# A change to a kernel

A Trainium2 kernel in Tile. Each change is traced through the code before it is run; then its result is given, and at the end why.

## The inputs

From the reference program:

~~~python
D_MODEL = 2048
BATCH = 1
SEQ = 256
DEPTH = 1
HEAD_DIM = 64
N_MIXERS = 4
GROUP_WIDTH = D_MODEL // N_MIXERS
N_HEADS = GROUP_WIDTH // HEAD_DIM
NSA_KV_HEADS = 2
NSA_GQA = N_HEADS // NSA_KV_HEADS
CMP_LEN = 32
CMP_STRIDE = 16
SLC_LEN = 64
SLC_TOP = 16
WINDOW = 512
FORCE_BONUS = 1.0e3
N_BUCKETS = 32
MAX_DISTANCE = 1024
CONV_W = 3
CHUNK = 128
Q_BLOCK = 128
D_FF = -(-8 * D_MODEL // (3 * 256)) * 256
NEG_INF = -1.0e30
A_Q_COLS = N_HEADS * HEAD_DIM
A_KV_COLS = 6 * NSA_KV_HEADS * HEAD_DIM
A_GATE_COLS = 3 * N_HEADS
B_COLS = 3 * GROUP_WIDTH
C_COLS = 2 * GROUP_WIDTH
D_COLS = 3 * GROUP_WIDTH
SPLIT_POINTS = (A_Q_COLS, A_Q_COLS + A_KV_COLS, A_Q_COLS + A_KV_COLS + A_GATE_COLS, A_Q_COLS + A_KV_COLS + A_GATE_COLS + B_COLS, A_Q_COLS + A_KV_COLS + A_GATE_COLS + B_COLS + C_COLS)
W_IN_COLS = SPLIT_POINTS[-1] + D_COLS
DEPTH_2 = 2
GRID_W = 64
N_MIXERS_2 = 2
BLOCK_Q = 128
ROPE_THETA = 10000.0
RMS_EPS = 1e-6
LN_EPS = 1e-5
A_HEADS = 16
A_KV_HEADS = 4
def setup_inputs(seed=0):
    out = dict(first_inputs(seed))
    for name, value in second_inputs(seed + 1).items():
        if name != "x":
            out[name + "_2"] = value
    return out
def setup_inputs(seed=0):
    import zlib
    import numpy as np
    out = dict(_drawn_inputs(seed))
    spreads = {}
    factors = {'q_gain': 4.786, 'k_gain': 4.59, 'attn_q_gain_2': 23.227, 'attn_k_gain_2': 25.2}
    for name, (base, spread) in spreads.items():
        noise = np.random.default_rng([zlib.crc32(name.encode()), seed]).standard_normal(out[name].shape)
        drawn = base * np.exp(spread * noise) if base else spread * noise
        out[name] = __import__('jax').numpy.asarray(drawn.astype(out[name].dtype))
    for name, factor in factors.items():
        out[name] = (out[name] * factor).astype(out[name].dtype)
    return out
~~~

## The kernel

This version passes the check below. Parts that the changes do not touch are left out, as marked.

~~~python
import math
from contextlib import ExitStack
import numpy as np
import concourse.bass as bass
import concourse.tile as tile
from concourse import mybir
F32 = mybir.dt.float32
F32R = mybir.dt.float32r
I32 = mybir.dt.int32
AF = mybir.ActivationFunctionType
OP = mybir.AluOpType
AX = mybir.AxisListType
PSUM = bass.MemoryType.PSUM
DRAM = bass.MemoryType.DRAM
P = 128
T = 256
D = 2048
KT = D // P
FF = 5632
HFF = FF // P // 2
NCMP = 15
NEG = -1.0e30
ALPHA = 4.0 ** 0.25
SA = 3
WFB = 4
LAG = 1
GT = [f"B{k}" for k in range(6, 16)] + [f"A{k}" for k in range(6)]
NT = [f"A{k}" for k in range(6, 16)] + [f"B{k}" for k in range(6)]
HEAD = [i + 4 * g for i in range(4) for g in range(2)]
ar = np.arange
def plan():
    allk = [ar(P) + P * k for k in range(KT)]
    J = []
    def job(stage, kind, rows, tiles, kc, tag):
        J.append(dict(stage=stage, kind=kind, rows=rows, tiles=tiles, kc=kc, tag=tag))
    w = "w_in"
    kv = lambda i, g: 512 + i * 128 + g * 64 + ar(64)
    cat = np.concatenate
    job("a", "T", allk, [(w, cat([kv(0, g), kv(1, g)])) for g in range(2)], 4, "kcvc")
    job("a", "N", allk, [(w, cat([HEAD[c] * 64 + ar(64) for c in range(8)]))], 2, "aq")
    kwg = cat([kv(2, 0), kv(2, 1), kv(4, 0), kv(4, 1)]
              + [1280 + ar(8) * 3 + j for j in range(3)])
    job("a", "N", allk, [(w, kwg)], 3, "ak")
    job("a", "N", allk, [(w, cat([kv(3, 0), kv(3, 1), kv(5, 0), kv(5, 1)]))], 4, "av")
    B0, C0, D0 = 1304, 2840, 3864
    def dqk(i):
        job("a", "T", allk, [(w, D0 + 128 * i + ar(P)), (w, D0 + 512 + 128 * i + ar(P))], 4, ("dqk", i))
    for i in range(4):
        dqk(i)
        J[-1]["raw"] = i == 1
    job("a", "N", allk, [(w, D0 + 1024 + ar(512))], 2, "dv")
    job("a", "N", allk, [(w, C0 + 512 + ar(512))], 2, "cv")
    job("a", "N", allk, [(w, C0 + ar(512))], 2, "cu")
    for i in range(4):
        job("a", "T", allk, [(w, B0 + 512 + 128 * i + ar(P)), (w, B0 + 1024 + 128 * i + ar(P))], 4, ("bch", i))
        if i % 2:
            job("a", "T", allk, [(w, B0 + 128 * j + ar(P)) for j in (i - 1, i)], 4, ("bb", i - 1))
    perm = mix_perm()
    mixk = [perm[P * k:P * k + P] for k in range(KT)]
    for m in range(4):
        job("b", "T", mixk, [("w_out", P * (4 * m + j) + ar(P)) for j in range(4)], 2, ("wo", m))
    def pair(ff):
        return [("w_ffn_gate", P * ff + ar(P)), ("w_ffn_up", P * ff + ar(P))]
    for h in range(2):
        f0 = h * HFF
        js = list(range(f0, f0 + HFF))
        if h == 0:
            job("c", "T", allk, pair(js[0]) + pair(js[1]), 2, ("gu", js[0], 2))
            js = js[2:]
        for f in js:
            job("c", "T", allk, pair(f), 4, ("gu", f, 1))
        rows = [P * (f0 + f) + ar(P) for f in range(HFF)]
        for m in range(4):
            job("c", "T", rows, [("w_ffn_down", P * (4 * m + j) + ar(P)) for j in range(4)], 2, ("dn", h, m))
    w = "attn_w_in_2"
    job("d", "N", allk, [(w, 2048 + ar(512)), (w, 2560 + ar(512))], 1, "kv")
    gt = lambda a: [(w, 3072 + P * j + ar(P)) for j in (a, a + 1)]
    qn = lambda j: job("d", "N", allk, [(w, 512 * j + ar(512))], 2, ("q", j))
    for q, gs in ((0, (0,)), (1, (2,)), (2, (4,)), (3, (6, 8, 10, 12, 14))):
        qn(q)
        for g in gs:
            job("d", "T", allk, gt(g), 4, ("g", g))
    for m in range(4):
        job("d", "T", allk, [("attn_w_out_2", P * (4 * m + j) + ar(P)) for j in range(4)], 2, ("ao", m))
    w = "ret_w_in_2"
    a64 = ar(64)
    def rt(base):
        return [(w, cat([base + a64, base + 128 + a64])), (w, cat([base + 64 + a64, base + 192 + a64]))]
    def rg(h):
        for j in (0, 2):
            job("e", "T", allk, [(w, 8192 + 512 * h + P * (j + z) + ar(P)) for z in range(2)], 4, ("rg", h, j))
    for h in range(8):
        if h == 0:
            job("e", "T", allk, rt(256 * h) + rt(2048 + 256 * h), 2, ("rqk", h, 0))
        else:
            job("e", "T", allk, rt(256 * h), 4, ("rqk", h, 0))
            job("e", "T", allk, rt(2048 + 256 * h), 4, ("rqk", h, 2))
        job("e", "N", allk, [(w, 4096 + 512 * h + ar(512))], 2, ("rv", h))
        if 1 <= h <= 6:
            rg(h - 1)
    rg(6)
    rg(7)
    rows = [P * k + ar(P) for k in range(32)]
    for m in range(4):
        job("e", "T", rows, [("ret_w_out_2", P * (4 * m + j) + ar(P)) for j in range(4)], 2, ("ro", m))
    return J
def mix_perm():
    a = np.concatenate([HEAD[c] * 64 + ar(64) for c in range(8)])
    return np.concatenate([a, 1536 + ar(512), 1024 + ar(512), 512 + ar(512)])
def units(jobs):
    off, out = {}, []
    for j in jobs:
        st = j["stage"]
        nc_ = sum(len(t[1]) for t in j["tiles"])
        K = len(j["rows"])
        sizes = [(min(j["kc"], K - c) * nc_, False) for c in range(0, K, j["kc"])]
        if j.get("raw"):
            sizes = [z for n in sizes for z in (n, (1024, True))]
        j["u0"] = len(out)
        for n, raw in sizes:
            assert n <= 1024
# ... lines 122 to 125 left out
def shape_consts():
# ... lines 127 to 153 left out
    def inv_freq(half):
        e = -(ar(0, half, 2).astype(np.float32)) / np.float32(half)
        return np.power(np.float32(10000.0), e).astype(np.float32)
# ... lines 157 to 160 left out
    sgn = np.tile(np.repeat([-1.0, 1.0], 32), 2).astype(one)
    lay = lambda a: a.reshape(2, P, 128).transpose(1, 0, 2).reshape(P, 256)
    c["acos"] = lay(np.cos(ang))
    c["asin"] = lay(np.sin(ang) * sgn)
# ... lines 165 to 172 left out
def pack_inputs(inp):
# ... lines 174 to 176 left out
    W = {"w_in": f["w_in"][0], "w_out": f["w_out"][0], "w_ffn_gate": f["w_ffn_gate"][0],
# ... lines 178 to 181 left out
    for j in jobs:
# ... lines 183 to 185 left out
        for name, cc in j["tiles"]:
# ... lines 187 to 197 left out
        K = len(j["rows"])
# ... lines 199 to 238 left out
    def __init__(self, period):
        self.tasks = []
        self.acc = 0.0
        self.period = period
    def add(self, gen):
        t = [gen, 1, True, None]
        self.tasks.append(t)
        return t
# ... lines 247 to 259 left out
    def adv(self, ns):
        self.acc += ns
        while self.acc >= self.period:
            self.acc -= self.period
            for t in list(self.tasks):
                t[1] -= 1
                if t[1] <= 0 and t[2] and not (t[3] is not None and t[3][2]):
                    self.step(t)
    def drain(self, *ts):
        for t in ts:
            while t[2]:
                self.step(t)
    def drain_all(self):
        while self.tasks:
            for q in list(self.tasks):
                if q[2]:
                    self.step(q)
class XS:
    def __init__(self, S, n=16):
        self.S, self.t, self.by = S, [None] * n, {}
    def __getitem__(self, k):
        while self.t[k] is None:
            self.S.step(self.by[k])
        return self.t[k]
def body(tc, a, out, stop=None, dbg=None):
    nc = tc.nc
    PE, ACT, V, G = nc.tensor, nc.scalar, nc.vector, nc.gpsimd
    jobs = plan()
    us, _ = units(jobs)
    jq = list(jobs)
    S = Sched(650.0)
    top = ExitStack()
    pc = top.enter_context(tc.tile_pool(name="pc", bufs=1))
    pw = top.enter_context(tc.tile_pool(name="pw", bufs=4))
    pxs = top.enter_context(tc.tile_pool(name="pxs", bufs=1))
    pst = top.enter_context(tc.tile_pool(name="pst", bufs=4, space=PSUM))
    psm = top.enter_context(tc.tile_pool(name="psm", bufs=4))
    top.enter_context(tc.manual_schedule())
    wf, wh, wl = {}, {}, {}
    pos = dict(ld=0, sp=0, lo=0, u=0)
    def load(to):
        while pos["ld"] < min(len(us), to):
            q = pos["ld"]
            st, o, n, raw = us[q]
            wf[q] = pw.tile([P, 1024], F32, name="wf", tag="wf", bufs=WFB)
            nc.sync.dma_start(wf[q][:, :n], a["w_" + st][o:o + P * n].rearrange("(p n) -> p n", p=P))
            pos["ld"] += 1
    def prefetch(to):
        to = min(len(us), to)
        while pos["sp"] < to:
            load(pos["sp"] + WFB)
            q = pos["sp"]
            st, o, n, raw = us[q]
            if not raw:
                wh[q] = pw.tile([P, 1024], F32R, name="wh", tag="wh", bufs=4)
                ACT.activation(wh[q][:, :n], wf[q][:, :n], AF.Copy)
            pos["sp"] += 1
        low(to - LAG)
    def low(to):
        while pos["lo"] < to:
            q = pos["lo"]
            st, o, n, raw = us[q]
            if not raw:
                wl[q] = pw.tile([P, 1024], F32R, name="wl", tag="wl", bufs=4)
                V.tensor_tensor(wl[q][:, :n], wf[q][:, :n], wh[q][:, :n].bitcast(F32), OP.subtract)
                del wf[q]
            pos["lo"] += 1
    def next_unit(hold=False):
        u = pos["u"]
        if not hold:
            prefetch(u + SA + 1 + any(us[q][3] for q in range(u, min(u + SA, len(us)))))
        low(u + 1)
        load(u + WFB + SA + 1)
        pos["u"] += 1
        if us[u][3]:
            return wf.pop(u), None
        return wh.pop(u), wl.pop(u)
    banks = dict(n=0, pools=[(pst, "st")] * 4)
    def st():
        p, tag = banks["pools"][banks["n"] % len(banks["pools"])]
        banks["n"] += 1
        return p.tile([P, 512], F32, name="st", tag=tag)
    def more_banks(pool, n):
        banks["pools"] = [(pst, "st")] * 4 + [(pool, f"sx{i}") for i in range(n)]
        banks["n"] = 0
    def job_T(j, xs, evac, tail=1, raw=None, one=False, ext=False):
        K, nt, kc = len(j["rows"]), len(j["tiles"]), j["kc"]
        ps = [st() for _ in range(nt)]
        nch = -(-K // kc)
        for c in range(nch - tail + 1):
            w, ks = {}, []
            for cc in range(c, nch if c == nch - tail else c + 1):
                k0 = cc * kc
                kn = min(kc, K - k0)
                h, l = next_unit(tail > 1 and cc == nch - 1)
                hv = h[:, :kn * nt * P].rearrange("p (k m) -> p k m", k=kn)
                lv = l[:, :kn * nt * P].rearrange("p (k m) -> p k m", k=kn)
                for k in range(kn):
                    ks.append(k0 + k)
                    w[k0 + k] = hv[:, k], lv[:, k]
            if c == nch - tail:
                order = [(m, k) for m in range(nt) for k in ks]
            else:
                order = [(m, k) for k in ks for m in range(nt)]
            rw = next_unit()[0] if raw else None
            for n, (m, kk) in enumerate(order):
                x = xs[kk]
                hv, lv = w[kk]
                if raw:
                    raw(rw, c, n)
                cs = slice(m * P, m * P + P)
                if ext:
                    PE.matmul(ps[m][:, :T + 4], hv[:, cs], x[:, :T + 4], start=kk == 0, stop=False)
                    PE.matmul(ps[m][:, :T], hv[:, cs], x[:, T + 4:], start=False, stop=False)
                    PE.matmul(ps[m][:, :T + 2], lv[:, cs], x[:, :T + 2], start=False, stop=kk == K - 1)
                    if kk == K - 1:
                        evac(m, ps[m])
                    S.adv(340)
                    continue
                if one:
                    PE.matmul(ps[m][:, :T], hv[:, cs], x[:, :T], start=kk == 0, stop=False)
                    PE.matmul(ps[m][:, :T], hv[:, cs], x[:, T:], start=False, stop=False)
                else:
                    PE.matmul(ps[m], hv[:, cs], x, start=kk == 0, stop=False)
                PE.matmul(ps[m][:, :T], lv[:, cs], x[:, :T], start=False, stop=kk == K - 1)
                if kk == K - 1:
                    evac(m, ps[m])
                S.adv(325)
    def job_N(j, xs, evac):
        K, kc = len(j["rows"]), j["kc"]
        ns = [len(t[1]) for t in j["tiles"]]
        tot = sum(ns)
        ps = [[st() for _ in range(2)] for _ in ns]
        for k0 in range(0, K, kc):
            kn = min(kc, K - k0)
            h, l = next_unit()
            for k in range(kn):
                kk = k0 + k
                x = xs[kk]
                o = k * tot
                for m, n in enumerate(ns):
                    for tt in range(2):
                        xh = x[:, tt * P:tt * P + P]
                        xl = x[:, T + tt * P:T + tt * P + P]
                        p = ps[m][tt][:, :n]
                        PE.matmul(p, xh, h[:, o:o + n], start=kk == 0, stop=False)
                        PE.matmul(p, xh, l[:, o:o + n], start=False, stop=False)
                        PE.matmul(p, xl, h[:, o:o + n], start=False, stop=kk == K - 1)
                        if kk == K - 1:
                            evac(m, tt, ps[m][tt])
                        S.adv(650 * n / 512)
                    o += n
    def take():
        return jq.pop(0)
    def small(w=1, dt=F32):
        return psm.tile([P, w], dt, name="sm", tag=f"sm{w}", bufs=10 if w <= 2 else 4)
    def rsqrt(dst, src, mul, add, w, np_=P):
        t = small(w)[:np_]
        if mul is None:
            v = src
        else:
            v = small(w)[:np_]
            V.tensor_scalar(v, src, mul, add, OP.mult, OP.add)
        V.tensor_scalar(dst.bitcast(I32), v.bitcast(I32), -0.5, float(0x5F3759DF), OP.mult, OP.add)
        for _ in range(3):
            V.tensor_tensor(t, dst, v, OP.mult)
            V.scalar_tensor_tensor(t, t, -0.5, dst, OP.mult, OP.mult)
            V.scalar_tensor_tensor(dst, t, 1.5, dst, OP.add, OP.mult)
    def newx(n, k):
        return xtile(f"{n}{k}", F32R)
    def xtile(t, dt):
        if t in GT:
            return pxs.tile([P, 516], dt, name="x" + t[0], tag="x" + t)[:, :512]
        return pxs.tile([P, 512], dt, name="x" + t[0], tag="x" + t)
    def newg(k):
        return pxs.tile([P, 516], F32R, name="xg", tag="x" + GT[k])
    def split(x, src, g=None):
        if g is None:
            ACT.activation(x[:, :T], src, AF.Copy)
            yield 1
            V.tensor_tensor(x[:, T:], src, x[:, :T].bitcast(F32), OP.subtract)
        else:
            ACT.activation(x[:, :T], src, AF.Copy, scale=g)
            yield 1
            V.scalar_tensor_tensor(x[:, T:], src, g, x[:, :T].bitcast(F32), OP.mult, OP.subtract)
    def put(xs, n, k, src, g=None):
        def gen():
            x = newx(n, k)
            yield from split(x, src, g)
            xs.t[k] = x
        xs.by[k] = S.add(gen())
    def run(gen):
        for _ in gen:
            pass
    def col_sums(pp, tag, tiles):
        pcs = pp.tile([P, 512], F32, name="pcs", tag=tag)
        z = 0
        for t in tiles:
            for tt in range(2):
                PE.matmul(pcs[:, z:z + 1], t[:, tt * P:tt * P + P], ones[:, 0:1], start=True, stop=True)
                z += 1
        return pcs
    def rms_rows(pp, tag, ss, n, rc, dg, dst):
        ps = col_sums(pp, tag, [ss])
        yield 1
        rsqrt(rc, ps[:, :2], 1.0 / n, 1e-6, 2)
        for z in range(2):
            V.tensor_scalar(dg[:, z * P:z * P + P], ident, rc[:, z:z + 1], None, OP.mult)
        yield 5
        pb = pp.tile([P, 512], F32, name="pb", tag=tag)
        PE.matmul(pb[:, :T], ones, dg, start=True, stop=True)
        ACT.activation(dst, pb[:, :T], AF.Copy)
    NVEC = 7 * 16 + 2 + 12 + 8 + 16
    vec = pc.tile([P, NVEC], F32, name="vec")
    ident = pc.tile([P, P], F32, name="ident")
    ones = pc.tile([P, P], F32, name="ones")
    lgd = pc.tile([P, 16], F32, name="lgd")
    V.memset(ones, 1.0)
    deps = pc.tile([P, 1], F32, name="deps")
# ... lines 479 to 484 left out
    dexp = vec[:, 134:150]
    xA, xB = XS(S), XS(S)
    p12, p1 = ExitStack(), ExitStack()
    q1 = p12.enter_context(tc.tile_pool(name="q1", bufs=1))
    pm = p1.enter_context(tc.tile_pool(name="pm", bufs=1, space=PSUM))
    pd = p1.enter_context(tc.tile_pool(name="pd", bufs=1, space=DRAM))
    s2 = lambda name, shape=(P, 512), dt=F32: q1.tile(list(shape), dt, name=name, tag="s2", bufs=30)
    s1 = lambda name, shape=(P, T): q1.tile(list(shape), F32, name=name, tag="s1", bufs=12)
    mA = lambda: pm.tile([P, 512], F32, name="mA", tag="mA", bufs=2)
    mB = lambda: pm.tile([P, 512], F32, name="mB", tag="mB", bufs=1)
    def load_x(order):
        r = []
        for z in range(8):
            t = s2("xr", (P, 2, T))
            nc.sync.dma_start(t, a["xT"][z])
            r += [t[:, 0], t[:, 1]]
            order(z)
        return r
    ACT.dma_start(vec, a["vecs"])
    load(1)
    xr = load_x(lambda z: load((z + 1) // 2 + 1))
    G.dma_start(ident, a["ident"])
    NC1 = 128 * 3 + 8 + 2 + 30
    c1 = q1.tile([P, NC1], F32, name="c1")
    G.dma_start(c1, a["c1"])
    v1 = q1.tile([P, 96], F32, name="v1")
# ... lines 511 to 514 left out
    nones = q1.tile([P, P], F32, name="nones")
    V.memset(nones, -1.0)
    R1 = q1.tile([P, T], F32, name="R1")
    R1c = q1.tile([P, 2], F32, name="R1c")
    prefetch(1)
    for k in range(16):
        x = newx("A", k)
        run(split(x, xr[k], g1[:, k:k + 1]))
        xA.t[k] = x
        if k % 4 == 3 and k < 12:
            prefetch(k // 4 + 2)
# ... lines 526 to 541 left out
    def bias_task():
# ... lines 543 to 552 left out
        d0 = pd.tile([8, 512], F32, name="d0")
        G.dma_start(d0, rb[:8, :])
        yield 7
        dr = pd.tile([P, 8 * 512], F32, name="dr")
        s0 = d0[:]
        G.dma_start(dr, bass.AP(tensor=s0.tensor, offset=s0.offset, ap=[[0, P], [1, 8 * 512]]))
# ... lines 559 to 567 left out
    def ev_sum(p, mk=s1):
        t = mk("evt")
        ACT.activation(t, p[:, T:], AF.Copy)
        s = mk("evs")
        V.tensor_tensor(s, p[:, :T], t, OP.add)
        return s
    def ev_nat(L, n, nm, mk):
        def f(m, tt, p):
            S.drain(tN1)
            L[tt] = mk(nm)
            ACT.activation(L[tt][:, :n], p[:, :n], AF.Copy, scale=R1c[:, tt:tt + 1])
        return f
    zT = s2("zT", (P, 2, T))
    zb = q1.tile([P, 2, NCMP, 32], F32, name="zb")
    zs = {}
    def ev_kcvc(m, p):
        zs[m] = ev_sum(p)
        if m:
            S.add(zb_task())
    def zb_task():
        yield tN1
        for g in range(2):
            G.tensor_tensor(zT[:, g, :], zs[g], R1, OP.mult)
        for g in range(2):
            base = zT[:, g, :]
            ov = bass.AP(tensor=base.tensor, offset=base.offset, ap=[base.ap[0], [16, NCMP], [1, 32]])
            G.tensor_tensor(zb[:, g], ov, posc[:, None, :].to_broadcast([P, NCMP, 32]), OP.add)
# ... lines 595 to 599 left out
    def gelu2(x, w, mk, e=G):
        q = mk("gq")[:, :w]
        e.tensor_tensor(q, x, x, OP.mult)
        yield 1
        V.tensor_scalar(q, q, 0.044715, 1.0, OP.mult, OP.add)
        yield 1
        e.tensor_tensor(q, q, x, OP.mult)
        yield 5
        ACT.activation(q, q, AF.Tanh, scale=math.sqrt(2.0 / math.pi))
        yield 2
        V.scalar_tensor_tensor(q, q, 1.0, x, OP.add, OP.mult)
        return q
# ... lines 612 to 643 left out
    def task_A():
# ... lines 645 to 678 left out
        for tt in range(2):
# ... lines 680 to 713 left out
            po = pm.tile([P, 512], F32, name="mO", tag="mO", bufs=1)
# ... lines 715 to 717 left out
            W = P * nkt
# ... lines 719 to 770 left out
    gate = [pc.tile([P, 24], F32, name=f"gate{tt}") for tt in range(2)]
    gq8 = pc.tile([P, 1], F32, name="gq8")
# ... lines 773 to 807 left out
    def ev_dqk(i):
        def f(m, p):
            s = ev_sum(p)
            G.tensor_tensor(dqk[m][i // 2][:, i % 2, :], s, R1, OP.mult)
        return f
    job_T(take(), xA, ev_dqk(0))
    ph = mB()
    def cmp(w, c, n):
        PE.matmul(ph[:, :30], w[:, n * P:n * P + P], zb[:, :, :, 8 * c + n], start=c + n == 0, stop=c == 3 and n == 7)
    job_T(take(), xA, ev_dqk(1), raw=cmp)
# ... lines 818 to 842 left out
        def post(pt, lb, dview):
            V.tensor_tensor(lb, lb, pt, OP.add)
            yield 1
            ACT.activation(lb, lb, AF.Exp)
            yield 1
            d = dview(lb)
            G.tensor_tensor(d, d, mlt[:, None, :].to_broadcast([P, d.shape[1], P]), OP.mult)
# ... lines 850 to 852 left out
        pend = None
# ... lines 854 to 899 left out
    def sg_task():
        yield 10
        for z in range(2):
            G.tensor_tensor(sg[z], sg[z], tril[:, None, :].to_broadcast([P, 4, P]), OP.mult)
# ... lines 904 to 928 left out
    bacc = q1.tile([P, T], F32, name="bacc")
    R1q = q1.tile([P, T], F32, name="R1q")
# ... lines 931 to 933 left out
    def by_task(i, c, h):
        zp = q1.tile([P, T + 2], F32, name="zp", tag="zp", bufs=1)
# ... lines 936 to 947 left out
    def ev_bch(i):
        def f(m, p):
            bch[m] = ev_sum(p)
            if m == 1:
                tBy[i] = S.add(by_task(i, bch[0], bch[1]))
        return f
    def ev_bb(i0):
        def f(m, p):
            i = i0 + m
            s = ev_sum(p)
            S.drain(tBy[i])
            last = i == 3
            r = braw[i // 2][:, i % 2, :]
            e = V if last else G
            e.tensor_tensor(r, s, zy[i], OP.mult)
            if nb[0] == 0:
                e.tensor_tensor(bacc, r, r, OP.mult)
            else:
                q = s1("bq")
                e.tensor_tensor(q, r, r, OP.mult)
                e.tensor_tensor(bacc, bacc, q, OP.add)
            nb[0] += 1
# ... lines 970 to 989 left out
        xB.by[k] = (tA, tD, tC)[k // 4]
    for k in range(12, 16):
        xB.by[k] = tB
    acc2 = q1.tile([P, T], F32, name="acc2")
    def sq_acc(k):
        if k == 0:
            G.tensor_tensor(acc2, xr[k], xr[k], OP.mult)
        else:
            q = s1("accq")
            ACT.activation(q, xr[k], AF.Square)
            G.tensor_tensor(acc2, acc2, q, OP.add)
    def ev_wo(mm):
        def f(m, p):
            k = 4 * mm + m
            V.tensor_tensor(xr[k], p[:, :T], xr[k], OP.add)
            V.tensor_tensor(xr[k], p[:, T:], xr[k], OP.add)
            def gen():
                yield 1
                x = newx("A", k)
                yield from split(x, xr[k], g2[:, k:k + 1])
                xA2.t[k] = x
                yield 3
                sq_acc(k)
            xA2.by[k] = S.add(gen())
        return f
    xA2 = XS(S)
    if dbg is not None and "mix" in dbg:
        for k in range(16):
            dump_t = q1.tile([P, 512], F32, name="dmp", tag="dmp", bufs=1)
# ... lines 1019 to 1027 left out
    xr = load_x(lambda z: None)
# ... lines 1029 to 1032 left out
    pm = p2.enter_context(tc.tile_pool(name="pm2", bufs=1, space=PSUM))
# ... lines 1034 to 1047 left out
    R2 = q1.tile([P, T], F32, name="R2")
    def norm2():
        for k in range(16):
            yield xA2.by[k]
        yield 2
        yield from rms_rows(pm, "m", acc2, D, small(2), t1("dg"), R2)
# ... lines 1054 to 1056 left out
        def f(m, p):
            S.drain(tN2)
            s = ev_sum(p, t1)
            j = f0 + m // 2 - h * HFF
            def gate():
                G.tensor_tensor(s, s, R2, OP.mult)
                yield 2
                ACT.activation(s, s, AF.Silu)
                yield 1
                G.tensor_tensor(s, s, R2, OP.mult)
            def up(tg, gs):
                yield 1
                yield tg
                V.tensor_tensor(s, s, gs, OP.mult)
                x = s2("act", (P, 512), F32R)
                yield 1
                yield from split(x, s)
                act.t[j] = x
            if m % 2 == 0:
                sg[0] = (S.add(gate()), s)
            else:
                act.by[j] = S.add(up(*sg[0]))
        return f
    def ev_dn(h, mm):
        def f(m, p):
            k = 4 * mm + m
            V.tensor_tensor(xr[k], p[:, :T], xr[k], OP.add)
            V.tensor_tensor(xr[k], p[:, T:], xr[k], OP.add)
            if h:
                put(x2, "B", k, xr[k])
        return f
# ... lines 1088 to 1138 left out
    class LN:
        tag = "m"
        NS = 4
        def __init__(self, pool, x, pair, done=None):
            self.base = pool
            t = lambda n: pool.tile([P, T], F32, name=n, tag=n)
            self.c, self.s, self.q = t("lnc"), t("lns"), t("lnq")
            self.x, self.pair, self.done = x, pair, done
            self.tpre = S.add(self.pre())
        def pools(self, pool, pp):
            self.pool, self.pp = pool, pp
        def pre(self):
            for k in range(16):
# ... lines 1152 to 1156 left out
                if k % 2:
                    t = self.base.tile([P, T], F32, name="lnt", tag="lnt", bufs=3)
# ... lines 1159 to 1163 left out
        def begin(self):
            self.task = S.add(self.shift())
        def shift(self):
            yield 5
            pb = self.pp.tile([P, 512], F32, name="lp", tag=self.tag)
# ... lines 1169 to 1179 left out
        def add(self, k):
            if k >= self.NS:
                S.add(self.stat(k))
            elif k == 0:
                G.tensor_copy(self.c, xr[k])
            else:
                G.tensor_tensor(self.c, self.c, xr[k], OP.add)
        def head(self):
            self.ps = self.pp.tile([P, 512], F32, name="pcs", tag=self.tag)
            for tt in range(2):
                PE.matmul(self.ps[:, 2 + tt:3 + tt], ones, deps, start=tt == 0, stop=False,
                          skip_group_check=True)
        def stat(self, k):
# ... lines 1193 to 1196 left out
            elif k < 14 or self.done:
                sq = self.base.tile([P, T], F32, name="lnt", tag="lnt", bufs=3)
# ... lines 1199 to 1209 left out
            else:
                sq = self.pool.tile([P, T], F32, name="lnu", tag=f"lnu{k}")
# ... lines 1212 to 1217 left out
        def sums(self, s, q, last):
            for z, t in ((0, s), (2, q)):
                for tt in range(2):
                    PE.matmul(self.ps[:, z + tt:z + tt + 1], t[:, tt * P:tt * P + P], ones[:, 0:1],
                              start=False, stop=last, skip_group_check=True)
        def finish(self):
# ... lines 1224 to 1231 left out
            dg = self.pool.tile([P, 512], F32, name="lndg", tag="lndg")
            rm = self.pool.tile([P, T], F32, name="lnrm", tag="lnrm")
            pb = self.pp.tile([P, 512], F32, name="lpb", tag=self.tag + "b")
# ... lines 1235 to 1247 left out
            pn = self.pp.tile([P, 512], F32, name="lpn", tag=self.tag)
            PE.matmul(pn[:, :T], ones, dg[:, T:], start=True, stop=True)
            self.rm = pb[:, :T], rm, pn[:, :T]
    def ev_res(ln, mm):
        def f(m, p):
            k = 4 * mm + m
            S.drain(ln.tpre)
            if k >= ln.NS:
                S.drain(ln.task)
            V.tensor_tensor(xr[k], p[:, :T], xr[k], OP.add)
            if mm < 3 or ln.done:
                V.tensor_tensor(xr[k], p[:, T:], xr[k], OP.add)
            ln.add(k)
        return f
    p3l, p3 = ExitStack(), ExitStack()
    pln = p3l.enter_context(tc.tile_pool(name="pln", bufs=1))
    q3 = p3.enter_context(tc.tile_pool(name="q3", bufs=1))
    pm = p3.enter_context(tc.tile_pool(name="pm3", bufs=1, space=PSUM))
    more_banks(pm, 0)
    w2 = lambda name, shape=(P, 512), dt=F32: q3.tile(list(shape), dt, name=name, tag="w2", bufs=13)
    w1 = lambda name: q3.tile([P, T], F32, name=name, tag="w1", bufs=6)
    mT = lambda: pm.tile([P, 512], F32, name="mT", tag="mT", bufs=1)
    mS = lambda: pm.tile([P, 512], F32, name="mS", tag="mS", bufs=1)
    mP = lambda: pm.tile([P, 512], F32, name="mP", tag="mP", bufs=1)
    mO = lambda: pm.tile([P, 512], F32, name="mO", tag="mO", bufs=1)
    cs = w2("cs", (P, 2, 2, P))
# ... lines 1274 to 1276 left out
    rope = q3.tile([P, 4, 2, P], F32, name="rope")
    for z in range(4):
        G.tensor_tensor(rope[:, z], cs[:, z % 2], gr[:, z:z + 1, :].to_broadcast([P, 2, P]), OP.mult)
    kTh = q3.tile([P, 4, T], F32R, name="kTh")
    kTl = q3.tile([P, 4, T], F32R, name="kTl")
    vh = q3.tile([P, 2, 512], F32R, name="vh")
    vl = q3.tile([P, 2, 512], F32R, name="vl")
    raw = {}
    def ev_kv(m, tt, p):
        if m == 0:
            raw[("k", tt)] = w2("kraw")
            ACT.activation(raw[("k", tt)], p, AF.Copy)
        else:
            ACT.activation(vh[:, tt], p, AF.Copy)
            V.tensor_tensor(vl[:, tt], p, vh[:, tt].bitcast(F32), OP.subtract)
    def ev_q(j):
        def f(m, tt, p):
            raw[(j, tt)] = w2("qraw")
            ACT.activation(raw[(j, tt)], p, AF.Copy)
        return f
# ... lines 1297 to 1333 left out
    def og_task(h, o):
        s = sl.pop(h)
        V.scalar_tensor_tensor(s, o, 0.5, s, OP.mult, OP.mult)
        x = newx("A", h)
        yield 10
        yield from split(x, s)
        og.t[h] = x
    osb = {}
    def heads():
        s1_, s2_ = {}, {}
        for n in range(18):
# ... lines 1345 to 1366 left out
            if n < 16:
# ... lines 1368 to 1371 left out
                for tt in range(2):
                    o = slice(tt * P, tt * P + P)
                    PE.matmul(pv[:, tt], qh[:, m, o], kTh[:, j], start=True, stop=False)
                    PE.matmul(pv[:, tt], qh[:, m, o], kTl[:, j], start=False, stop=False)
                    PE.matmul(pv[:, tt], ql[:, m, o], kTh[:, j], start=False, stop=True)
            if pt is not None:
                ph_, pl_ = w2("ph", (P, 2, T), F32R), w2("pl", (P, 2, T), F32R)
# ... lines 1379 to 1384 left out
            if pt is not None:
                V.tensor_tensor(pl_, pv1, ph_.bitcast(F32), OP.subtract)
                s2_[n - 1] = (ph_, pl_)
            yield 1
# ... lines 1389 to 1407 left out
    def ev_g(j0):
        def f(m, p):
            h = j0 + m
            t = w1("evt")
            ACT.activation(t, p[:, T:], AF.Copy)
            s = q3.tile([P, T], F32, name="sl", tag="sl", bufs=8)
            V.tensor_tensor(s, p[:, :T], t, OP.add)
            def gen():
                yield 2
                ACT.activation(t, s, AF.Tanh, scale=0.5)
                yield 8
                V.scalar_tensor_tensor(s, t, 1.0, s, OP.add, OP.mult)
                sl[h] = s
                if h in osb:
                    yield from og_task(h, osb.pop(h))
                else:
                    og.by[h] = tH
            og.by[h] = S.add(gen())
        return f
    job_N(take(), x2, ev_kv)
    tK = S.add(qk_task("k", 1, kTh, kTl, None, True))
    tH = None
    while jq[0]["tag"][0] in ("q", "g"):
        j = take()
        if j["tag"][0] == "q":
            z = j["tag"][1]
            job_N(j, x2, ev_q(z))
            S.drain(tK)
            qT3[z] = (q3.tile([P, 4, T], F32R, name="qh", tag="qh", bufs=2),
                      q3.tile([P, 4, T], F32R, name="ql", tag="ql", bufs=2),
                      q3.tile([P, 4, 2], F32, name="rs", tag="rs", bufs=2))
            tQ[z] = S.add(qk_task(z, 0, *qT3[z], False))
            if z == 0:
                tH = S.add(heads())
        else:
            job_T(j, x2, ev_g(j["tag"][1]))
    def pair0(k):
        if k in (0, 14):
            return pln.tile([P, 512], F32, name="xr", tag=f"xr{k}")
        return pxs.tile([P, 512], F32, name="xr", tag=f"xB{k // 2 - 1}")
    xg, x3 = XS(S), XS(S)
    def gain(k):
        if k >= 10:
            yield 4
        x = newg(k)
        g = lng[0][:, k:k + 1]
        ACT.activation(x[:, :T], xr[k], AF.Copy, scale=g)
        G.tensor_copy(x[:, T:T + 4], cgb[:, k])
        yield 2
        V.scalar_tensor_tensor(x[:, T + 4:], xr[k], g, x[:, :T].bitcast(F32), OP.mult, OP.subtract)
        xg.t[k] = x
    def gain_by(k):
        xg.by[k] = S.add(gain(k))
        if k == 15:
            tap.append(S.add(norm0()))
            tap.append(S.add(apply0()))
        yield 1
    ln0 = LN(pln, x2, pair0, gain_by)
    job_T(take(), og, ev_res(ln0, 0), 2)
    S.drain_all()
    p3.close()
    p3 = ExitStack()
    q3 = p3.enter_context(tc.tile_pool(name="q3b", bufs=1))
    pm = p3.enter_context(tc.tile_pool(name="pm3b", bufs=1, space=PSUM))
    more_banks(pm, 2)
    ln0.pools(q3, pm)
    cgb = q3.tile([P, 16, 4], F32R, name="cgb")
    for z, v in enumerate((lng[0], lnb[0])):
        ACT.activation(cgb[:, :, z], v, AF.Copy)
        V.tensor_tensor(cgb[:, :, 2 + z], v, cgb[:, :, z].bitcast(F32), OP.subtract)
    tap = []
    def norm0():
        yield 4
        ln0.head()
        ln0.sums(ln0.s, ln0.q, True)
        yield 1
        yield from ln0.finish()
    def apply0():
        yield tap[0]
        rm = ln0.rm
        for z in range(2):
            G.tensor_tensor(xr[z], xr[z], rm[1], OP.mult)
        pend = []
        for k in range(16):
            if k + 2 < 16:
                G.tensor_tensor(xr[k + 2], xr[k + 2], rm[1], OP.mult)
            V.tensor_tensor(xr[k], xr[k], rm[2], OP.add)
            x = xtile(NT[k], F32R)
            y = q3.tile([P, T], F32, name="lny", tag="lny", bufs=4)
            g, o = lng[0][:, k:k + 1], lnb[0][:, k:k + 1]
            ACT.activation(x[:, :T], xr[k], AF.Identity, scale=g, bias=o)
            if k % 3 == 1:
                V.tensor_scalar(y, xr[k], g, o, OP.mult, OP.add)
            else:
                ACT.activation(y, xr[k], AF.Identity, scale=g, bias=o)
            pend.append((k, x, y))
            while len(pend) > (0 if k == 15 else 1):
                kk, px, py = pend.pop(0)
                (G if kk % 3 == 1 else V).tensor_tensor(px[:, T:], py, px[:, :T].bitcast(F32), OP.subtract)
                x3.t[kk] = px
            yield 1 + (k % 3 > 0)
    ln0.begin()
    for mm in range(1, 4):
        job_T(take(), og, ev_res(ln0, mm), 2)
    while len(xg.by) < 16:
        for t in list(S.tasks):
            S.step(t)
    for k in range(16):
        x3.by[k] = tap[1]
# ... lines 1517 to 1519 left out
    if stop == "x3":
        p3.close()
        p3l.close()
        top.close()
        return
    qkr, vhl, onT = {}, {}, {}
    spare = [0]
    def xa_tile(name, shape=(P, 512)):
        spare[0] += 1
        t = xtile(GT[spare[0] % 16], F32)
        return t[:, :shape[1]] if len(shape) == 2 else t.rearrange("p (a t) -> p a t", a=shape[1])
    def ev_first(m, p):
        w, s = m // 2, m % 2
        if s == 0:
            qkr[(0, w)] = xa_tile("qkr", (P, 2, T))
        S.drain(tap[0])
        gb = small(2)
        V.tensor_reduce(gb, p[:, T:T + 4].rearrange("p (a b) -> p b a", a=2), AX.X, OP.add)
        q = qkr[(0, w)][:, s]
        V.tensor_tensor(q, p[:, :T], ln0.rm[1], OP.mult)
        V.scalar_tensor_tensor(q, ln0.rm[2], gb[:, 0:1], q, OP.mult, OP.add)
        ACT.activation(q, q, AF.Identity, bias=gb[:, 1:2])
    def ev_rqk(h, m0, mk):
        def f(m, p):
            w, s = (m + m0) // 2, (m + m0) % 2
            if s == 0:
                qkr[(h, w)] = mk("qkr", (P, 2, T))
            t = mk("evt")[:, :T]
            ACT.activation(t, p[:, T:], AF.Copy)
            V.tensor_tensor(qkr[(h, w)][:, s], p[:, :T], t, OP.add)
        return f
    job_T(take(), xg, ev_first, ext=True)
    more_banks(pm, 0)
    p4o, p4 = ExitStack(), ExitStack()
    def phase4():
        nonlocal pog, q4, pm, m1, m2, rc_, rsn
        S.drain_all()
        p3.close()
        p3l.close()
        pog = p4o.enter_context(tc.tile_pool(name="pog", bufs=1))
        q4 = p4.enter_context(tc.tile_pool(name="q4", bufs=1))
        pm = p4.enter_context(tc.tile_pool(name="pm4", bufs=1, space=PSUM))
        c4 = q4.tile([P, 512 + 512 + T + 512], F32, name="c4")
        G.dma_start(c4, a["c4"])
        m1, m2 = c4[:, 0:512], c4[:, 512:1024]
        rc_, rsn = c4[:, 1024:1280], c4[:, 1280:1792]
        tRo[0] = S.add(task_rope(0))
    pog = q4 = m1 = m2 = rc_ = rsn = None
    r2 = lambda name, shape=(P, 512), dt=F32: q4.tile(list(shape), dt, name=name, tag="r2", bufs=12)
    r1 = lambda name: q4.tile([P, T], F32, name=name, tag="r1", bufs=5)
    og = XS(S, 32)
    def newog(k):
        if k < 16:
            return xtile(GT[k], F32R)
        return pog.tile([P, 512], F32R, name="og", tag=f"og{k}")
    def ev_rv(h):
        def f(m, tt, p):
            if (h, tt) == (0, 0):
                phase4()
            if tt == 0:
                vhl[h] = (q4.tile([P, 2, 512], F32R, name="vh", tag="vh", bufs=1),
                          q4.tile([P, 2, 512], F32R, name="vl", tag="vl", bufs=1))
            hi, lo = vhl[h]
            ACT.activation(hi[:, tt], p, AF.Copy)
            V.tensor_tensor(lo[:, tt], p, hi[:, tt].bitcast(F32), OP.subtract)
        return f
    def ev_rg(h, j):
        def f(m, p):
            jj = j + m
            t, s = r1("evt"), r1("gs")
            ACT.activation(t, p[:, T:], AF.Copy)
            V.tensor_tensor(s, p[:, :T], t, OP.add)
            def gen():
                yield 2
                ACT.activation(t, s, AF.Tanh, scale=0.5)
                yield 2
                V.scalar_tensor_tensor(s, t, 1.0, s, OP.add, OP.mult)
                yield tR[h]
                V.scalar_tensor_tensor(s, onT[h][:, jj], 0.5, s, OP.mult, OP.mult)
                x = newog(4 * h + jj)
                yield 3
                yield from split(x, s)
                og.t[4 * h + jj] = x
            og.by[4 * h + jj] = S.add(gen())
        return f
    rq = {}
    def task_rope(h):
        if h == 0:
            yield 8
        xs_ = [qkr.pop((h, w)) for w in range(2)]
        ms = []
        for x in xs_:
            m = r2("rm", (P, 2, T))
            G.tensor_tensor(m, x[:, ::-1], rsn.rearrange("p (a t) -> p a t", a=2), OP.mult)
            V.tensor_tensor(x, x, rc_[:, None, :].to_broadcast([P, 2, T]), OP.mult)
            ms.append(m)
            yield 1
        dm = q4.tile([P, 2, T], F32, name="dm", tag="dm", bufs=1)
        df = dm.rearrange("p a t -> p (a t)")
        V.tensor_scalar(df, m1, lgd[:, h:h + 1], None, OP.mult)
        V.scalar_tensor_tensor(df, m2, lgd[:, 8 + h:9 + h], df, OP.mult, OP.add)
        yield 1
        V.tensor_tensor(xs_[0], xs_[0], ms[0], OP.add)
        ACT.activation(df, df, AF.Exp)
        yield 2
        res = [(r2("rh", (P, 2, T), F32R), r2("rl", (P, 2, T), F32R)) for _ in range(2)]
        V.tensor_tensor(xs_[1], xs_[1], ms[1], OP.add)
        ACT.activation(res[0][0], xs_[0], AF.Copy)
        yield 1
        V.tensor_tensor(res[0][1], xs_[0], res[0][0].bitcast(F32), OP.subtract)
        ACT.activation(res[1][0], xs_[1], AF.Copy)
        yield 2
        V.tensor_tensor(res[1][1], xs_[1], res[1][0].bitcast(F32), OP.subtract)
        yield 8
        (qh, ql), (kh, kl) = res
        ps = pm.tile([P, 512], F32, name="mS", tag="mS", bufs=1)
        pv = ps.rearrange("p (a t) -> p a t", a=2)
        for st_ in range(2):
            i = 0
            o = slice(st_ * P, st_ * P + P)
            for jj in range(2):
                for l, r in ((kh, qh), (kh, ql), (kl, qh)):
                    PE.matmul(pv[:, st_], l[:, jj, o], r[:, jj], start=i == 0, stop=i == 5)
                    i += 1
            yield 1
        ph_, pl_ = r2("ph", (P, 2, T), F32R), r2("pl", (P, 2, T), F32R)
        V.scalar_tensor_tensor(dm, pv, 0.0625, dm, OP.mult, OP.mult)
        yield 1
        ACT.activation(ph_, dm, AF.Copy)
        yield 1
        V.tensor_tensor(pl_, dm, ph_.bitcast(F32), OP.subtract)
        rq[h] = (ph_, pl_)
        yield 1
    def task_pv(h):
        yield 2
        yield tRo[h]
        ph_, pl_ = rq.pop(h)
        vh_, vl_ = vhl.pop(h)
        onT[h] = q4.tile([P, 4, T], F32, name="onT", tag="onT", bufs=2)
        on, pos_ = [], []
        mv, r = small(4), small(2)
        yield 2
        for tt in range(2):
            po = pm.tile([P, 512], F32, name="mO", tag="mO", bufs=2)
# ... lines 1664 to 1676 left out
        for tt in range(2):
            x = r2("on")
            V.tensor_scalar(x, pos_[tt], mv[:, 2 * tt:2 * tt + 1], r[:, tt:tt + 1], OP.subtract, OP.mult)
            on.append(x)
        yield 10
        for tt in range(2):
            pt = pm.tile([P, 512], F32, name="mT", tag="mT", bufs=1)
# ... lines 1684 to 1687 left out
            yield 5
    tRo, tR = {}, {}
    while jq[0]["tag"][0] != "ro":
        j = take()
        tg = j["tag"]
        h = tg[1]
        if tg[0] == "rqk":
            job_T(j, x3, ev_rqk(h, tg[2], lambda n, shape=None: r2(n, shape) if shape else r1(n)))
            if tg[2]:
                tRo[h] = S.add(task_rope(h))
# ... lines 1698 to 1704 left out
    q5 = p4o.enter_context(tc.tile_pool(name="q5", bufs=1))
    pm = p4o.enter_context(tc.tile_pool(name="pm5", bufs=1, space=PSUM))
    more_banks(pm, 2)
    ln1 = LN(q5, x3, lambda k: q5.tile([P, 512], F32, name="xr", tag=f"yr{k}"))
    ln1.pools(q5, pm)
    for mm in range(4):
        job_T(take(), og, ev_res(ln1, mm), 2, one=mm == 3)
# ... lines 1712 to 1723 left out
        ACT.activation(xr[k], xr[k], AF.Identity, scale=lng[1][:, k:k + 1], bias=lnb[1][:, k:k + 1])
# ... lines 1725 to 1727 left out
_NAMES = ["x", "w_in", "w_out", "norm_mix", "norm_ffn", "q_gain", "k_gain", "cmp_pos", "cmp_w1", "cmp_w2",
# ... lines 1729 to 1731 left out
def kernel(**inputs):
    import concourse.bacc as bacc
    from concourse.bass_utils import run_bass_kernel_spmd
    arrays = pack_inputs({k: inputs[k] for k in _NAMES})
    nc = bacc.Bacc("TRN2", target_bir_lowering=False, num_devices=1)
    aps = {k: nc.dram_tensor(f"in_{k}", v.shape, mybir.dt.from_np(v.dtype), kind="ExternalInput").ap()
           for k, v in arrays.items()}
    out = nc.dram_tensor("out_0_dram", (D, T), F32, kind="ExternalOutput").ap()
    with tile.TileContext(nc) as tc:
        body(tc, aps, out)
    r = run_bass_kernel_spmd(nc, [{f"in_{k}": v for k, v in arrays.items()}], core_ids=[0])
    return np.ascontiguousarray(r.results[0]["out_0_dram"].T)[None]
~~~

## The check

Each version is built for the chip and then run in the instruction-level simulator with its race detector on. The run must end, and the outputs must be finite and agree with the reference within bounds. A version can fail by a data race, a semaphore race, a deadlock, NaN or inf, wrong values, a read of memory that it has not written, or a refusal by the build. The simulator fills memory that was never written with NaN and refuses most reads of bytes that still belong to an earlier tile. Tile gives a tile its slot at its first write; tiles of one tag take their slots in the order in which the code first writes them, while other ready work may be reordered; a deadlock over slots is found when the kernel is built. The race detector takes semaphore waits and drains, with what follows from them, as order. Queue order serves between TensorE's matmuls and transposes, except in the row-tile case below; on another engine it does not order a compute instruction's write after an earlier compute instruction's read, whatever the distance. It also counts as data races, when nothing orders them, two engines on one PSUM bank and 32-partition quadrant, reads included; two matmuls from different row tiles of one tiling mode into one bank and quadrant; and two Pool instructions in which different Q7 cores both read or both write the same 16 partitions, the cores being counted from each operand's start partition. A wait on an engine's compute instruction covers its earlier compute instructions. Most reads of SBUF or PSUM bytes last written under another tensor's name are refused, padding included.

## Change 1, to the kernel above

~~~diff
--- before.py
+++ after.py
@@ -24,8 +24,6 @@
 SA = 3
 WFB = 4
 LAG = 1
-GT = [f"B{k}" for k in range(6, 16)] + [f"A{k}" for k in range(6)]
-NT = [f"A{k}" for k in range(6, 16)] + [f"B{k}" for k in range(6)]
 HEAD = [i + 4 * g for i in range(4) for g in range(2)]
 ar = np.arange
 def plan():
@@ -93,8 +91,11 @@
         if h == 0:
             job("e", "T", allk, rt(256 * h) + rt(2048 + 256 * h), 2, ("rqk", h, 0))
         else:
-            job("e", "T", allk, rt(256 * h), 4, ("rqk", h, 0))
+            if h > 1:
+                job("e", "T", allk, rt(256 * h), 4, ("rqk", h, 0))
             job("e", "T", allk, rt(2048 + 256 * h), 4, ("rqk", h, 2))
+        if h == 0:
+            job("e", "T", allk, rt(256), 4, ("rqk", 1, 0))
         job("e", "N", allk, [(w, 4096 + 512 * h + ar(512))], 2, ("rv", h))
         if 1 <= h <= 6:
             rg(h - 1)
@@ -370,7 +371,7 @@
                 cs = slice(m * P, m * P + P)
                 if ext:
                     PE.matmul(ps[m][:, :T + 4], hv[:, cs], x[:, :T + 4], start=kk == 0, stop=False)
-                    PE.matmul(ps[m][:, :T], hv[:, cs], x[:, T + 4:], start=False, stop=False)
+                    PE.matmul(ps[m][:, :T], hv[:, cs], x[:, T + 4:2 * T + 4], start=False, stop=False)
                     PE.matmul(ps[m][:, :T + 2], lv[:, cs], x[:, :T + 2], start=False, stop=kk == K - 1)
                     if kk == K - 1:
                         evac(m, ps[m])
@@ -426,13 +427,7 @@
             V.scalar_tensor_tensor(t, t, -0.5, dst, OP.mult, OP.mult)
             V.scalar_tensor_tensor(dst, t, 1.5, dst, OP.add, OP.mult)
     def newx(n, k):
-        return xtile(f"{n}{k}", F32R)
-    def xtile(t, dt):
-        if t in GT:
-            return pxs.tile([P, 516], dt, name="x" + t[0], tag="x" + t)[:, :512]
-        return pxs.tile([P, 512], dt, name="x" + t[0], tag="x" + t)
-    def newg(k):
-        return pxs.tile([P, 516], F32R, name="xg", tag="x" + GT[k])
+        return pxs.tile([P, 512], F32R, name=f"x{n}", tag=f"x{n}{k}")
     def split(x, src, g=None):
         if g is None:
             ACT.activation(x[:, :T], src, AF.Copy)
@@ -1447,14 +1442,12 @@
         return pxs.tile([P, 512], F32, name="xr", tag=f"xB{k // 2 - 1}")
     xg, x3 = XS(S), XS(S)
     def gain(k):
-        if k >= 10:
-            yield 4
-        x = newg(k)
+        x = q3.tile([P, 528], F32R, name="xg", tag=f"xg{k}")
         g = lng[0][:, k:k + 1]
         ACT.activation(x[:, :T], xr[k], AF.Copy, scale=g)
         G.tensor_copy(x[:, T:T + 4], cgb[:, k])
         yield 2
-        V.scalar_tensor_tensor(x[:, T + 4:], xr[k], g, x[:, :T].bitcast(F32), OP.mult, OP.subtract)
+        V.scalar_tensor_tensor(x[:, T + 4:2 * T + 4], xr[k], g, x[:, :T].bitcast(F32), OP.mult, OP.subtract)
         xg.t[k] = x
     def gain_by(k):
         xg.by[k] = S.add(gain(k))
@@ -1492,20 +1485,20 @@
             if k + 2 < 16:
                 G.tensor_tensor(xr[k + 2], xr[k + 2], rm[1], OP.mult)
             V.tensor_tensor(xr[k], xr[k], rm[2], OP.add)
-            x = xtile(NT[k], F32R)
+            x = newx("B", (k + 6) % 16)
             y = q3.tile([P, T], F32, name="lny", tag="lny", bufs=4)
             g, o = lng[0][:, k:k + 1], lnb[0][:, k:k + 1]
             ACT.activation(x[:, :T], xr[k], AF.Identity, scale=g, bias=o)
-            if k % 3 == 1:
-                V.tensor_scalar(y, xr[k], g, o, OP.mult, OP.add)
+            if k % 2:
+                G.tensor_scalar(y, xr[k], g, o, OP.mult, OP.add)
             else:
                 ACT.activation(y, xr[k], AF.Identity, scale=g, bias=o)
             pend.append((k, x, y))
-            while len(pend) > (0 if k == 15 else 1):
+            while len(pend) > (0 if k == 15 else 1 if k < 3 else 2):
                 kk, px, py = pend.pop(0)
-                (G if kk % 3 == 1 else V).tensor_tensor(px[:, T:], py, px[:, :T].bitcast(F32), OP.subtract)
+                V.tensor_tensor(px[:, T:], py, px[:, :T].bitcast(F32), OP.subtract)
                 x3.t[kk] = px
-            yield 1 + (k % 3 > 0)
+            yield 2 + (k % 3 > 0)
     ln0.begin()
     for mm in range(1, 4):
         job_T(take(), og, ev_res(ln0, mm), 2)
@@ -1526,16 +1519,15 @@
     spare = [0]
     def xa_tile(name, shape=(P, 512)):
         spare[0] += 1
-        t = xtile(GT[spare[0] % 16], F32)
-        return t[:, :shape[1]] if len(shape) == 2 else t.rearrange("p (a t) -> p a t", a=shape[1])
-    def ev_first(m, p):
+        return pxs.tile(list(shape), F32, name=name, tag=f"xA{spare[0] % 16}")
+    def ev_first(h, m, p):
         w, s = m // 2, m % 2
         if s == 0:
-            qkr[(0, w)] = xa_tile("qkr", (P, 2, T))
+            qkr[(h, w)] = xa_tile("qkr", (P, 2, T))
         S.drain(tap[0])
         gb = small(2)
         V.tensor_reduce(gb, p[:, T:T + 4].rearrange("p (a b) -> p b a", a=2), AX.X, OP.add)
-        q = qkr[(0, w)][:, s]
+        q = qkr[(h, w)][:, s]
         V.tensor_tensor(q, p[:, :T], ln0.rm[1], OP.mult)
         V.scalar_tensor_tensor(q, ln0.rm[2], gb[:, 0:1], q, OP.mult, OP.add)
         ACT.activation(q, q, AF.Identity, bias=gb[:, 1:2])
@@ -1548,7 +1540,8 @@
             ACT.activation(t, p[:, T:], AF.Copy)
             V.tensor_tensor(qkr[(h, w)][:, s], p[:, :T], t, OP.add)
         return f
-    job_T(take(), xg, ev_first, ext=True)
+    for h in range(2):
+        job_T(take(), xg, lambda m, p: ev_first(h, m, p), ext=True)
     more_banks(pm, 0)
     p4o, p4 = ExitStack(), ExitStack()
     def phase4():
@@ -1570,7 +1563,7 @@
     og = XS(S, 32)
     def newog(k):
         if k < 16:
-            return xtile(GT[k], F32R)
+            return newx("A", k)
         return pog.tile([P, 512], F32R, name="og", tag=f"og{k}")
     def ev_rv(h):
         def f(m, tt, p):
@@ -1605,7 +1598,7 @@
     rq = {}
     def task_rope(h):
         if h == 0:
-            yield 8
+            yield 6
         xs_ = [qkr.pop((h, w)) for w in range(2)]
         ms = []
         for x in xs_:
~~~

### Trace

1. Hunks in diff order.
 - `GT` and `NT` are removed.
 - In `plan`, the job `("rqk",1,0)` moves to just before `("rv",0)`.
 - The `ext` matmul takes `x[:, T + 4:2 * T + 4]`.
 - `newx` becomes a plain [P,512] tile in `pxs`; `xtile` and `newg` go.
 - `gain` allocates `xg` [P,528] in `q3`, tags xg0..xg15, and loses its `yield 4`.
 - `apply0` puts x3 in tags xB(k+6)%16, uses `G.tensor_scalar` on odd k, keeps `pend` deeper and yields more.
 - `xa_tile` uses tags xA; `ev_first` takes `h`; the `ext` job runs twice; `newog` uses tags xA.
 - `task_rope(0)` starts with `yield 6` in place of 8.

2. Job order. For h=0 the list is rqk 0, rqk(1,0), rv 0. For h=1 it is rqk(1,2), rv 1, then rg(0,0) and rg(0,2). The two `take()` calls in `for h in range(2)` receive rqk 0 and rqk(1,0). `rt(256)` equals `rt(256 * 1)`, so the columns are right. With kc=4 and 256 columns, a unit has 1024 elements, within the assertion. The lambda reads `h` late, but `job_T` calls `evac` inside the same trip, so `h` is right. For h=1, m=0,1 gives w=0, s=0,1: `qkr[(1,0)]`. Later `ev_rqk(1,2)` gives w=1. Both keys exist for `task_rope(1)`.

3. `xg` shape. Columns 0..255 are hi, 256..259 come from `cgb`, and 260..515 are lo. Reads cover 0..259, 260..515 and 0..257. Columns 516..527 are never read. The bytes read are all written.

4. Is `q3` the new pool when `gain` runs? `gain_by` is reached through `ln0` after `ln0.begin()`, by the printed order; `q3b` is opened before that. The lines of `stat` and `shift` that call it are left out. Space: 16 x 2112 = 33792 bytes plus 4 KiB of `lny`, 3 KiB of lndg and lnrm, and small tiles. The preceding `q3` held about 76 KiB (w2 26, w1 6, rope 4, kT 8, v 8, sl 8, qh/ql 16) at the same stack position, so the growth fits.

5. Do the x3 tags collide with live rows? `pair0` puts rows 2..13 in xB0..xB5, two to a tile. x3[0..9] goes to xB6..xB15, which held x2[6..15]. x3[10] goes to xB0 (rows 2,3), last read at trip 3; x3[13] to xB3 (rows 8,9); x3[15] to xB5 (rows 12,13), last read at trip 13. Every old reader is emitted before the new first write. `gain(15)` needs two more ticks, while `norm0` begins with `yield 4`, and the evacuation that drains `tap[0]` comes after all 16 `xg` were fetched. No clash.

6. `lny` with four slots: at k=4 `pend` reaches 3 and pops k=2; y(k) reuses y(k-4), whose subtract was emitted by trip k-2. At k=15 everything drains. `G.tensor_scalar` has SBUF operands only, with [P,1] scalars from SBUF, and all start at partition 0. The PSUM operand `rm[2]` stays with VectorE.

7. xA tags: `spare` gives qkr(0,0) xA1, qkr(0,1) xA2, qkr(1,0) xA3. The old occupants are `og` tiles, read by the finished output jobs. New `og[3]` goes to xA3 after rg(0,2), well after `task_rope(1)` has read it. PSUM: the 4-bank and 2-bank jobs come from six st/sx banks, with two left for tags m and mb; eight in all.

8. Moving rqk(1,0) removes a job between rv 0 and the creation of `task_rope(1)`. Does anything with one buffer depend on that distance? `dm` is `tag="dm", bufs=1`. Ticks are 650 ns; `job_N` advances 650 per (k, tt), and a two-tile `job_T` advances 32 x 325 = 10400, or 16 ticks.
 `phase4` runs in the rv 0 evacuation with kk=15, tt=0, drains all, then adds `task_rope(0)`. Taking a numeric yield as that many ticks (`step` is left out, but `adv` counts `t[1]` down), its steps fall at:
 - tick 1: `yield 6`
 - ticks 7, 8: the two multiplies
 - tick 9: `dm` first written
 - tick 10: add and Exp; ticks 12, 13, 15: splits, then `yield 8`
 - ticks 23, 24: matmuls
 - tick 25: `V.scalar_tensor_tensor(dm, pv, 0.0625, dm, ...)`
 - tick 26: `ACT.activation(ph_, dm, ...)`
 - tick 27: `V.tensor_tensor(pl_, dm, ...)`, the last read.

9. Rv 0 ends at tick 2. Rqk(1,2) takes ticks 3..18; its `xs[kk]` steps nothing, because rv 0 has already fetched all of x3, and `ev_rqk` drains nothing. The printed branch then does `tRo[h] = S.add(task_rope(h))` with no wait on `tRo[0]`. `task_rope(1)` has no initial yield: tick 19 multiplies w=0, tick 20 w=1, tick 21 writes `V.tensor_scalar(df, m1, lgd[:, h:h + 1], ...)` into a second `dm`.
 That write is at tick 21, before the first `dm` is used at ticks 25 to 27. The only slot is released after those uses. The VectorE write stands ahead, in code order, of VectorE instructions that must run before the release, so under `manual_schedule` keeping the emitted order, it waits on instructions behind it. The Trainium skill states that VectorE's queue is strict FIFO.

10. The same count before the change: rqk(1,0) and rqk(1,2) took 32 ticks, so `task_rope(1)` began at tick 35, when `task_rope(0)` with `yield 8` had ended at tick 30. The removed distance was the protection. Shortening 8 to 6 recovers two ticks, while about seven are missing even with it.

11. `vh`, `vl` with bufs=1: `task_pv(0)` resumes at tick 28 and starts its tt loop at tick 30. The rv 1 evacuation comes after tick 48. Its matmul lines are left out, but 18 ticks of margin stand there.

12. Weighing. Data, shapes, tags and space close. What remains is the single `dm` slot: head 1 writes it some six ticks before head 0's last reads. It is certain if emitted order is kept; if the builder may pass later VectorE work ahead of the blocked write, it clears. Lines 1698 to 1704 are left out and could hold a drain after rv 0. The forecast is a slot deadlock found at the build.

Verdict before the run: it deadlocks (chance of passing: 38 in 100).

### Result

The version deadlocked.

~~~text
DeadlockException: Deadlock detected!
Tile dm_15459 (needed by I-15460, InstTensorScalarPtr from kernel.py::1612) is waiting for a slot of tag 'dm' (without tag= or offset=, a tile's tag is its name) of pool 'q4' (bufs=1); all of that tag's slots are held by dm_15365.
Tile wf_15442 (needed by I-15443, InstDMACopy from kernel.py::306) is waiting for a slot of tag 'wf' (without tag= or offset=, a tile's tag is its name) of pool 'pw' (bufs=4); all of that tag's slots are held by wf_15325, wf_15347, wf_15380, wf_15410.
If the tiles on a line above must be live at the same time, raise bufs= for their tag or give some of them another tag.
  line 1733, in kernel: with tile.TileContext(nc) as tc:
~~~

## Trying a fix

Step 9 already found this fault. The waiting dm_15459 is head 1's tile at `V.tensor_scalar(df, m1, ...)`; dm_15365 is head 0's, holding the only slot. The `wf` wait follows from the stall. Head 1 must start after `tRo[0]` ends, which needs no space.

~~~diff
--- before.py
+++ after.py
@@ -1600,4 +1600,6 @@
         if h == 0:
             yield 6
+        elif h == 1:
+            yield tRo[0]
         xs_ = [qkr.pop((h, w)) for w in range(2)]
         ms = []
~~~

Head 1 now emits its `dm` write only after head 0's last read, near tick 30 and not 21. It should end near tick 50, about when the rv 1 evacuation comes; later heads keep their timing. No byte is added, and at most about 11 of the 12 `r2` slots are live. The risks are the left-out body of `task_pv`, and a fault in the new `xg` or `apply0` code that the deadlock hid. Chance of passing: 82 in 100.

The patched version passed the check.

The run confirms that the slot fault is gone and that no second fault was hidden; it confirms neither the ticks nor the `r2` count, and the patched version was not run on a chip. The patch cures the fault for the check. "Head 1 must start after `tRo[0]` ends" is too strong: only its `dm` write has to wait, so a yield before that line would keep the overlap of the first multiplies.

## Why change 1 failed

The statement of the check gives a tile its slot at its first write. The message gives the rest: the tag `dm` has `bufs=1`, and head 0's tile still holds the slot that head 1's first write needs. Before the change no printed line ordered the two tasks explicitly: the `("rqk", 1, 0)` job stood between them, after `("rv", 0)`, and supplied the distance. With the job moved ahead of `("rv", 0)`, head 1's first write of `dm` is emitted on VectorE before head 0's last uses of its own `dm`, two of which are VectorE instructions, so the write and the release wait for each other.

On a chip. The build stops while the instructions are being ordered, so no program exists and nothing reaches a chip.

The trace in hindsight. The forecast was right. Steps 8 and 9 decided it, and step 10 names the lost protection. The ticks recount: 2 tiles by 16 rows at 325 gives 10400, 16 whole periods of 650. They rest on the left-out `step`, and step 9 assumed that emitted order is kept; the result supports both in outcome, not tick by tick. It also settles step 12's doubt that left-out lines "could hold a drain after rv 0". Step 4 rests partly on the left-out `stat` and `shift`, and step 11 on `task_pv`; the patched version's pass bears both out in outcome.

To carry over. When a job is moved out from between two tasks that share the slots of a tag, count whether the later task's first write is still emitted after the last use of the tile whose slot it needs, or whether an explicit yield on the earlier task orders them. If it is emitted earlier, ask whether any of those uses stands behind the write in its engine's queue, or depends on work that does: that is what makes the deadlock.
